# Output projection, post-norm and final store: last layer's closing half-block cut into two 256-column parts, and the mean of squares rescaled on ScalarE

A Trainium2 kernel in raw Bass, reviewed for correctness before it was run.

## The reference

~~~python
import math
import jax, jax.numpy as jnp
from jax import lax
import numpy as np
D_MODEL = 1024
BATCH = 1
SEQ = 256
DEPTH = 2
D_MIX = D_MODEL
DIFF_WIDTH = D_MIX // 2
DSA_WIDTH = D_MIX - DIFF_WIDTH
DIFF_HEADS = 4
DIFF_V_DIM = DIFF_WIDTH // DIFF_HEADS
DIFF_QK_DIM = DIFF_V_DIM // 2
DSA_HEADS = 4
DSA_HEAD_DIM = DSA_WIDTH // DSA_HEADS
IDX_HEADS = 8
IDX_DIM = 64
INDEX_TOPK = 256
ROPE_THETA = 500000.0
ROPE_FRACTION = 4
Q_BLOCK = 128
NORM_EPS = 1e-6
SUBLN_EPS = 1e-5
LN_EPS = 1e-6
SPLIT_SIZES = (
    DIFF_WIDTH, DIFF_WIDTH, DIFF_WIDTH, DIFF_WIDTH,
    DSA_WIDTH, DSA_WIDTH, DSA_WIDTH, DSA_WIDTH,
    IDX_HEADS * IDX_DIM, IDX_DIM, IDX_HEADS,
)
N_IN = sum(SPLIT_SIZES)
SPLIT_OFFSETS = [int(o) for o in np.cumsum(SPLIT_SIZES)[:-1]]
kernel_name = 'hybrid_diffattn_dsa_parallel_heads'
def rms_norm(x, w, eps):
    xf = x.astype(jnp.float32)
    y = xf * lax.rsqrt(jnp.mean(xf * xf, axis=-1, keepdims=True) + eps)
    return (y * w.astype(jnp.float32)).astype(x.dtype)
def layer_norm(x, w, b, eps):
    xf = x.astype(jnp.float32)
    mu = jnp.mean(xf, axis=-1, keepdims=True)
    xc = xf - mu
    y = xc * lax.rsqrt(jnp.mean(xc * xc, axis=-1, keepdims=True) + eps)
    return (y * w.astype(jnp.float32) + b.astype(jnp.float32)).astype(x.dtype)
def rope_tables(positions, head_dim):
    rot = head_dim // ROPE_FRACTION
    inv = ROPE_THETA ** (-jnp.arange(0, rot, 2, dtype=jnp.float32) / rot)
    ang = positions.astype(jnp.float32)[:, None] * inv[None, :]
    return jnp.cos(ang), jnp.sin(ang)
def apply_rope(x, cos, sin):
    half = cos.shape[-1]
    shape = (1, x.shape[1]) + (1,) * (x.ndim - 3) + (half,)
    c = cos.reshape(shape)
    s = sin.reshape(shape)
    xf = x.astype(jnp.float32)
    x1 = xf[..., :half]
    x2 = xf[..., half:2 * half]
    out = jnp.concatenate([x1 * c - x2 * s, x2 * c + x1 * s, xf[..., 2 * half:]], axis=-1)
    return out.astype(x.dtype)
def diff_attention(q, k, v, lam):
    b, s, h = q.shape[0], q.shape[1], q.shape[2]
    e = v.shape[-1]
    n_blocks = s // Q_BLOCK
    scale = DIFF_QK_DIM ** -0.5
    qf = q.astype(jnp.float32)
    kf = k.astype(jnp.float32)
    vf = v.astype(jnp.float32)
    kpos = jnp.arange(s)
    def block(i):
        qb = lax.dynamic_slice_in_dim(qf, i * Q_BLOCK, Q_BLOCK, axis=1)
        qpos = i * Q_BLOCK + jnp.arange(Q_BLOCK)
        sc = jnp.einsum('bqhcd,bkhcd->bhcqk', qb, kf) * scale
        causal = kpos[None, :] <= qpos[:, None]
        sc = jnp.where(causal, sc, -jnp.inf)
        p = jax.nn.softmax(sc, axis=-1)
        attn = p[:, :, 0] - lam * p[:, :, 1]
        return jnp.einsum('bhqk,bkhe->bqhe', attn, vf)
    out = lax.map(block, jnp.arange(n_blocks))
    return out.transpose(1, 0, 2, 3, 4).reshape(b, s, h, e)
def dsa_attention(q, k, v, qi, ki, wi):
    b, s, h, d = q.shape
    n_sel = min(INDEX_TOPK, s // 4)
    n_blocks = s // Q_BLOCK
    scale = DSA_HEAD_DIM ** -0.5
    qf = q.astype(jnp.float32)
    kf = k.astype(jnp.float32)
    vf = v.astype(jnp.float32)
    qif = qi.astype(jnp.float32)
    kif = ki.astype(jnp.float32)
    wif = wi.astype(jnp.float32)
    kpos = jnp.arange(s)
    gather = jax.vmap(lambda arr, idx: arr[idx])
    def block(i):
        start = i * Q_BLOCK
        qb = lax.dynamic_slice_in_dim(qf, start, Q_BLOCK, axis=1)
        qib = lax.dynamic_slice_in_dim(qif, start, Q_BLOCK, axis=1)
        wib = lax.dynamic_slice_in_dim(wif, start, Q_BLOCK, axis=1)
        qpos = start + jnp.arange(Q_BLOCK)
        logits = jnp.einsum('bqhd,bkd->bqhk', qib, kif)
        score = jnp.einsum('bqhk,bqh->bqk', jax.nn.relu(logits), wib)
        causal = kpos[None, :] <= qpos[:, None]
        score = jnp.where(causal[None], score, -jnp.inf)
        _, idx = lax.top_k(score, n_sel)
        valid = idx <= qpos[None, :, None]
        k_sel = gather(kf, idx)
        v_sel = gather(vf, idx)
        sc = jnp.einsum('bqhd,bqkhd->bhqk', qb, k_sel) * scale
        sc = jnp.where(valid[:, None], sc, -jnp.inf)
        p = jax.nn.softmax(sc, axis=-1)
        return jnp.einsum('bhqk,bqkhd->bqhd', p, v_sel)
    out = lax.map(block, jnp.arange(n_blocks))
    return out.transpose(1, 0, 2, 3, 4).reshape(b, s, h, d)
def hybrid_layer(x, ropes, pre_w, post_w, w_in, w_out, lq1, lk1, lq2, lk2,
                 subln_w, ikn_w, ikn_b, lambda_init):
    (cos_d, sin_d), (cos_s, sin_s), (cos_i, sin_i) = ropes
    b, s, _ = x.shape
    h = rms_norm(x, pre_w, NORM_EPS)
    proj = jnp.einsum('bsd,dn->bsn', h, w_in)
    dq, dk, dv, dg, sq, sk, sv, sg, iq, ik, iw = jnp.split(proj, SPLIT_OFFSETS, axis=-1)
    dq = apply_rope(dq.reshape(b, s, DIFF_HEADS, 2, DIFF_QK_DIM), cos_d, sin_d)
    dk = apply_rope(dk.reshape(b, s, DIFF_HEADS, 2, DIFF_QK_DIM), cos_d, sin_d)
    dv = dv.reshape(b, s, DIFF_HEADS, DIFF_V_DIM)
    f32 = jnp.float32
    lam = (jnp.exp(jnp.sum(lq1.astype(f32) * lk1.astype(f32)))
           - jnp.exp(jnp.sum(lq2.astype(f32) * lk2.astype(f32))) + lambda_init)
    oa = diff_attention(dq, dk, dv, lam)
    oa = rms_norm(oa, subln_w, SUBLN_EPS) * (1.0 - lambda_init)
    oa = oa.reshape(b, s, DIFF_WIDTH).astype(x.dtype) * jax.nn.silu(dg)
    sq = apply_rope(sq.reshape(b, s, DSA_HEADS, DSA_HEAD_DIM), cos_s, sin_s)
    sk = apply_rope(sk.reshape(b, s, DSA_HEADS, DSA_HEAD_DIM), cos_s, sin_s)
    sv = sv.reshape(b, s, DSA_HEADS, DSA_HEAD_DIM)
    iq = apply_rope(iq.reshape(b, s, IDX_HEADS, IDX_DIM), cos_i, sin_i)
    ik = apply_rope(layer_norm(ik, ikn_w, ikn_b, LN_EPS), cos_i, sin_i)
    iw = iw * (IDX_HEADS ** -0.5 * IDX_DIM ** -0.5)
    ob = dsa_attention(sq, sk, sv, iq, ik, iw)
    ob = ob.reshape(b, s, DSA_WIDTH).astype(x.dtype) * jax.nn.silu(sg)
    mix = jnp.concatenate([oa, ob], axis=-1)
    y = jnp.einsum('bsm,md->bsd', mix, w_out)
    return x + rms_norm(y, post_w, NORM_EPS)
def setup_inputs(seed: int = 0) -> dict:
    key = jax.random.key(seed)
    ks = jax.random.split(key, 14)
    nrm = jax.random.normal
    f32 = jnp.float32
    return {
        'x': nrm(ks[0], (BATCH, SEQ, D_MODEL), f32),
        'positions': jnp.arange(SEQ, dtype=jnp.int32),
        'pre_norm_w': 1.0 + 0.02 * nrm(ks[1], (DEPTH, D_MODEL), f32),
        'post_norm_w': 1.0 + 0.02 * nrm(ks[2], (DEPTH, D_MODEL), f32),
        'w_in': nrm(ks[3], (DEPTH, D_MODEL, N_IN), f32) * D_MODEL ** -0.5,
        'w_out': nrm(ks[4], (DEPTH, D_MIX, D_MODEL), f32) * D_MIX ** -0.5,
        'lambda_q1': 0.1 * nrm(ks[5], (DEPTH, DIFF_QK_DIM), f32),
        'lambda_k1': 0.1 * nrm(ks[6], (DEPTH, DIFF_QK_DIM), f32),
        'lambda_q2': 0.1 * nrm(ks[7], (DEPTH, DIFF_QK_DIM), f32),
        'lambda_k2': 0.1 * nrm(ks[8], (DEPTH, DIFF_QK_DIM), f32),
        'diff_subln_w': 1.0 + 0.02 * nrm(ks[9], (DEPTH, DIFF_V_DIM), f32),
        'idx_k_norm_w': 1.0 + 0.02 * nrm(ks[10], (DEPTH, IDX_DIM), f32),
        'idx_k_norm_b': 0.02 * nrm(ks[11], (DEPTH, IDX_DIM), f32),
    }
def reference(x, positions, pre_norm_w, post_norm_w, w_in, w_out, lambda_q1, lambda_k1,
              lambda_q2, lambda_k2, diff_subln_w, idx_k_norm_w, idx_k_norm_b):
    ropes = (rope_tables(positions, DIFF_QK_DIM),
             rope_tables(positions, DSA_HEAD_DIM),
             rope_tables(positions, IDX_DIM))
    h = x
    for layer in range(DEPTH):
        lambda_init = 0.8 - 0.6 * math.exp(-0.3 * layer)
        h = hybrid_layer(h, ropes, pre_norm_w[layer], post_norm_w[layer], w_in[layer],
                         w_out[layer], lambda_q1[layer], lambda_k1[layer], lambda_q2[layer],
                         lambda_k2[layer], diff_subln_w[layer], idx_k_norm_w[layer],
                         idx_k_norm_b[layer], lambda_init)
    return h
_drawn_inputs = setup_inputs
def setup_inputs(seed=0):
    import zlib
    import numpy as np
    out = dict(_drawn_inputs(seed))
    spreads = {}
    factors = {}
    for name, (base, spread) in spreads.items():
        noise = np.random.default_rng([zlib.crc32(name.encode()), seed]).standard_normal(out[name].shape)
        drawn = base * np.exp(spread * noise) if base else spread * noise
        out[name] = __import__('jax').numpy.asarray(drawn.astype(out[name].dtype))
    for name, factor in factors.items():
        out[name] = (out[name] * factor).astype(out[name].dtype)
    return out
~~~

## The kernel before

This version passed the check below.

Parts that the change does not touch are left out, as marked.

~~~python
from contextlib import ExitStack
import numpy as np
import concourse.bass as bass
from concourse import mybir
F32 = mybir.dt.float32
F32R = mybir.dt.float32r
I32 = mybir.dt.int32
ALU = mybir.AluOpType
ACT = mybir.ActivationFunctionType
AX = mybir.AxisListType
P = 128
DEPTH = 2
SEQ = 256
D_MODEL = 1024
WIDTH = 512
HEADS = 4
E = WIDTH // HEADS
DIFF_QK = E // 2
IDX_HEADS = 8
IDX_DIM = WIDTH // IDX_HEADS
N_IN = 9 * WIDTH + IDX_DIM + IDX_HEADS
TOPK = min(256, SEQ // 4)
ROPE_THETA = 500000.0
ROPE_FRACTION = 4
NORM_EPS, SUBLN_EPS, LN_EPS = 1e-6, 1e-5, 1e-6
BLOCKS = SEQ // P
KT = D_MODEL // P
FIRST_TILES = 2
WARM_UP = 7
HALF = KT // 2
PRE_N = DEPTH * KT + DEPTH
XT_N = PRE_N + KT * SEQ
NEG = -1e30
TAKEN = -3e38
TAKEN_ABOVE = -2e38
IQ, DG, TAIL, SG, DQ, DK, SQ, SK, DV, SV = range(10)
COLUMNS = [(8, WIDTH), (3, WIDTH), (9, IDX_DIM + IDX_HEADS), (7, WIDTH), (0, WIDTH), (1, WIDTH),
           (4, WIDTH), (5, WIDTH), (2, WIDTH), (6, WIDTH)]
CHUNKS = len(COLUMNS)
IN_UNITS = 2 * CHUNKS
UNITS = IN_UNITS + 4
GROUPS = BLOCKS * CHUNKS
RING = 4
assert UNITS % RING == 0
TAIL_GROUP, TAIL_BACK = BLOCKS * TAIL, BLOCKS * TAIL + 1
TAIL_N = COLUMNS[TAIL][1]
REST = [(c, b) for c in range(2, CHUNKS) for b in range(BLOCKS)]
def order(layer):
    return ([(0, 0), (0, 1), (1, 0), (1, 1)] if layer == 0 else [(0, 0), (1, 0), (0, 1), (1, 1)]) + REST
def place(layer, chunk, b):
    return order(layer).index((chunk, b))
HD = DIFF_QK // ROPE_FRACTION // 2
HS = E // ROPE_FRACTION // 2
NF = HD + HS
ROW = dict(lq1=DIFF_QK, lk1=DIFF_QK, lq2=DIFF_QK, lk2=DIFF_QK, ik_w=IDX_DIM, ik_b=IDX_DIM,
           post=D_MODEL, lam_init=1, one_minus=1)
AT = {}
for _name, _n in ROW.items():
    AT[_name] = (sum(ROW[x] for x in AT), sum(ROW[x] for x in AT) + _n)
ROW_N = sum(ROW.values())
T_IQ, T_IK, T_DQ, T_DK, T_SQ, T_PD0, T_PD1A = 4, 6, 7, 9, 11, 13, 14
T_SK, T_PD1B, T_MD0, T_PS0, T_MD1, T_PS1A, T_PS1B, T_MS0, T_MS1 = 15, 17, 18, 19, 20, 21, 22, 23, 24
T_USES = 25
S_IDX, S_DIFF0, S_DIFF1, S_DSA0, S_DSA1 = 0, 6, 8, 12, 13
S_USES = 15
# ... lines 66 to 70 left out
def build_trunk(nc, x, x_t, positions, freqs, rows, w_in, w_out, out):
    ctx = ExitStack()
    with ctx:
        def sb(name, shape, dt=F32):
            return ctx.enter_context(nc.sbuf_tensor(name, shape, dt))
        def pb(name, shape, dt=F32):
            return ctx.enter_context(nc.psum_tensor(name, shape, dt))
        def sem(name):
            return ctx.enter_context(nc.semaphore(name))
# ... lines 80 to 130 left out
        A = [pb("bank_a0", [P, WIDTH]), pb("bank_a1", [P, WIDTH])]
        S = [pb("bank_s0", [P, WIDTH]), pb("bank_s1", [P, WIDTH])]
        T = [pb("bank_t0", [P, WIDTH]), pb("bank_t1", [P, WIDTH])]
        O = [pb("bank_o0", [P, WIDTH]), pb("bank_o1", [P, WIDTH])]
        Y = [[A[1], A[0]], S]
# ... lines 136 to 155 left out
        x_ready = count("x_ready", 2 * BLOCKS, -2 * BLOCKS)
        out_landed = sem("out_landed")
        t_filled = count("t_filled", T_USES, -T_IQ)
        t_drained = count("t_drained", T_USES, -T_IQ)
# ... lines 160 to 164 left out
        o_squared = count("o_squared", 2)
        x_squared = count("x_squared", 2)
        y_squared = count("y_squared", 2 * BLOCKS)
        mean_ready = count("mean_ready", 2)
        rx_ready = count("rx_ready", 2)
        ry_ready = count("ry_ready", 2)
        ro_ready = count("ro_ready", 2)
        ik_var = count("ik_var", 1)
        ik_rstd = count("ik_rstd", 1)
        ik_ready = count("ik_ready", 1)
        h_hi_done = count("h_hi_done", 4, -4)
        h_lo_done = count("h_lo_done", 4, -4)
        rope_done = count("rope_done", 5)
        subln_ready = count("subln_ready", 1)
        combined = count("combined", 3)
        mixn_ready = count("mixn_ready", 4, 2)
        lam_summed = count("lam_summed", 1)
        lam_exped = count("lam_exped", 1)
        ident_ready = sem("ident_ready")
        neg_half_ready = sem("neg_half_ready")
        causal_ready = sem("causal_ready")
        angles_ready = sem("angles_ready")
        trig_ready = sem("trig_ready")
        pool_chain = count("pool_chain", POOL_STEPS)
        dve_chain = count("dve_chain", DVE_STEPS)
        pool_setup = sem("pool_setup")
        def chunk_width(u):
            return COLUMNS[u // 2][1] if u < IN_UNITS else WIDTH
        def unit(ring, u):
            return ring[:, u % RING, :, 0:chunk_width(u)]
        def weights(layer, u):
            if u < IN_UNITS:
                part, width = COLUMNS[u // 2]
                k0, c0, w = u % 2 * HALF * P, part * WIDTH, w_in
            else:
                width = WIDTH
                k0, c0, w = (u - IN_UNITS) // 2 * HALF * P, (u - IN_UNITS) % 2 * WIDTH, w_out
            return w[layer, k0:k0 + HALF * P, c0:c0 + width].rearrange("(k p) n -> p k n", p=P)
        def param(name):
            a, b = AT[name]
            return prm[:, a:b]
        def bank_of(layer, g):
            if layer == 0 and g in (2, 3):
                return S[g - 2]
            return A[(g if g < TAIL_BACK else g - 1) % 2]
        pre = xt[:, 0:DEPTH * KT].rearrange("p (l k) -> p l k", l=DEPTH)
        subln_in = xt[:, DEPTH * KT:PRE_N]
        def x_at(b, k):
            return PRE_N + ((k // FIRST_TILES * BLOCKS + b) * FIRST_TILES + k % FIRST_TILES) * P
        def tile(ring, k):
            return ring[:, 0, k:k + 1, :]
        def piece(ring, u, i):
            return ring[:, u, FIRST_TILES * i:FIRST_TILES * (i + 1), :]
# ... lines 218 to 222 left out
        def _(sp):
            cuts = [0, x_at(1, 0)] + [x_at(0, FIRST_TILES * q) for q in range(1, 4)] + [XT_N]
            def turned(i):
                sp.dma_start(xt[:, cuts[i]:cuts[i + 1]], x_t[:, cuts[i]:cuts[i + 1]]).then_inc(xt_landed[i], 16)
            turned(0)
            turned(1)
            turned(2)
            sp.dma_start(piece(raw, 0, 1), weights(0, 0)[:, FIRST_TILES:HALF, :]).then_inc(raw_landed[0].sem, 16)
            turned(3)
            sp.dma_start(piece(raw, 1, 0), weights(0, 1)[:, 0:FIRST_TILES, :]).then_inc(piece_landed, 16)
            sp.dma_start(pos_i[:, :], positions).then_inc(small_landed, 16)
            sp.dma_start(frq[:, :], freqs.to_broadcast([P, NF])).then_inc(small_landed, 16)
            turned(4)
            sp.dma_start(piece(raw, 1, 1), weights(0, 1)[:, FIRST_TILES:HALF, :]).then_inc(raw_landed[1].sem, 16)
            for u in range(2, RING):
                sp.dma_start(unit(raw, u), weights(0, u)).then_inc(raw_landed[u].sem, 16)
            for b in range(BLOCKS):
                sp.dma_start(xres[:, b, :], x[0, b * P:(b + 1) * P, :]).then_inc(x_landed[b], 16)
            sp.dma_start(prm[:, :], rows[0:1, :].to_broadcast([P, ROW_N])).then_inc(prm_landed.sem, 16)
            for layer in range(DEPTH):
                for u in range(UNITS - RING):
                    sp.wait_ge(lo_done.sem, lo_done.at(layer, u + 1))
                    sp.dma_start(unit(raw, u + RING), weights(layer, u + RING)).then_inc(raw_landed[u % RING].sem, 16)
                if layer < DEPTH - 1:
                    for u in range(RING):
                        sp.wait_ge(lo_done.sem, lo_done.at(layer, UNITS - RING + u + 1))
                        sp.dma_start(unit(raw, u), weights(layer + 1, u)).then_inc(raw_landed[u].sem, 16)
                    sp.wait_ge(y_read.sem, y_read.at(layer, 2))
                    sp.dma_start(prm[:, :], rows[layer + 1:layer + 2, :].to_broadcast([P, ROW_N])).then_inc(prm_landed.sem, 16)
            for b in range(BLOCKS):
                for n in range(2):
                    part = slice(n * WIDTH, (n + 1) * WIDTH)
                    sp.wait_ge(x_ready.sem, x_ready.at(DEPTH, 2 * b + n + 1))
                    sp.dma_start(out[0, b * P:(b + 1) * P, part], xres[:, b, part]).then_inc(out_landed, 16)
            sp.wait_ge(out_landed, 16 * 2 * BLOCKS)
        @block.tensor
        def _(pe):
            def turn_x(layer, b):
                for n in range(2):
                    pe.wait_ge(x_ready.sem, x_ready.at(layer, 2 * b + n + 1))
                    pe.wait_ge(t_drained.sem, t_drained.at(layer, 2 * b + n - 1))
                    for k in range(HALF):
                        at = (HALF * n + k) * P
                        mm = pe.transpose(T[n][:, k * P:(k + 1) * P], xres[:, b, at:at + P], ident[:, :])
                    mm.then_inc(t_filled.sem, 1)
            def body(layer):
                def bank_t(j):
                    if layer or j >= T_IQ + 2:
                        pe.wait_ge(t_drained.sem, t_drained.at(layer, j - 1))
                    return T[j % 2]
                def bank_s(j):
                    if j < 2:
                        pe.wait_ge(y_read.sem, y_read.at(layer, 0))
                    else:
                        pe.wait_ge(s_freed.sem, s_freed.at(layer, j - 1))
                    return S[j % 2]
                def turn(j, parts):
                    bank = bank_t(j)
                    for n, part in enumerate(parts):
                        mm = pe.transpose(bank[:, n * P:(n + 1) * P], part, ident[:, :])
                    mm.then_inc(t_filled.sem, 1)
                def turn_nat(j, slot, rope):
                    pe.wait_ge(rope_done.sem, rope_done.at(layer, rope))
# ... lines 286 to 306 left out
                def opening():
# ... lines 308 to 325 left out
                    for q in range(1, KT // FIRST_TILES):
# ... lines 327 to 343 left out
                        if last:
                            mm.then_inc(proj_done.sem, 1)
                        step(h_hi, w_lo, 1, ks)
                        pe.wait_ge(turned_lo, 2 * q + FIRST_TILES + 2)
                        mm = step(h_lo, w_hi, 1, ks, stop=True)
                        if q % 2:
                            mm.then_inc((proj_done if last else first_half_used).sem, 1)
                def first(g):
                    if layer == 0 and g < 4:
# ... lines 353 to 355 left out
                    else:
                        pe.wait_ge(proj_moved.sem, proj_moved.at(layer, g - 2 if g == TAIL_BACK + 1 else g - 1))
                    mm = part_of(g, 0)
                    if order(layer)[g][1] == 1:
                        mm.then_inc(first_half_used.sem, 1)
                def second(g):
                    part_of(g, 1).then_inc(proj_done.sem, 1)
                def tail_products():
                    bank = bank_of(layer, TAIL_GROUP)[0:TAIL_N, 0:SEQ]
                    pe.wait_ge(proj_moved.sem, proj_moved.at(layer, TAIL_GROUP - 1))
                    for half in range(2):
                        u = 2 * TAIL + half
                        pe.wait_ge(lo_done.sem, lo_done.at(layer, u + 1))
                        for i, (w, x) in enumerate(((w_hi, h_hi), (w_hi, h_lo), (w_lo, h_hi))):
                            for kk in range(HALF):
                                mm = pe.matmul(bank, unit(w, u)[:, kk, :], x[:, HALF * half + kk, :],
                                               start=half == 0 and i == 0 and kk == 0,
                                               stop=half == 1 and i == 2 and kk == HALF - 1)
                        mm.then_inc((first_half_used if half == 0 else proj_done).sem, 1)
                def tail_back():
                    pe.wait_ge(proj_moved.sem, proj_moved.at(layer, TAIL_GROUP + 1))
                    for b in range(BLOCKS):
                        mm = pe.transpose(bank_of(layer, TAIL_BACK)[:, b * TAIL_N:(b + 1) * TAIL_N],
                                          tail_t[:, b * P:(b + 1) * P], ident[0:TAIL_N, 0:TAIL_N])
                    mm.then_inc(proj_done.sem, 1)
                def index_logits(j, b, pairs):
                    banks, n = (bank_s(j), bank_s(j + 1)), P * (b + 1)
                    for i, pair in enumerate(pairs):
                        for odd in range(2):
# ... lines 385 to 387 left out
                            if i == len(pairs) - 1:
                                mm.then_inc(s_filled.sem, 1)
                def diff_scores(j, b, heads):
                    banks, n = (bank_s(j), bank_s(j + 1)), P * (b + 1)
                    for i, h in enumerate(heads):
                        for m in range(2):
# ... lines 394 to 396 left out
                            if i == len(heads) - 1:
                                mm.then_inc(s_filled.sem, 1)
                def dsa_scores(j, b, heads):
                    bank, n = bank_s(j), P * (b + 1)
                    for i, h in enumerate(heads):
                        mm = pe.matmul(bank[:, i * n:(i + 1) * n], sqT[:, h, b * P:(b + 1) * P],
                                       skT[:, h, 0:n], start=True, stop=True)
                    mm.then_inc(s_filled.sem, 1)
                def turn_probs(j, use, b, heads):
                    n = P * (b + 1)
                    turn(j, [pbuf[:, use % 4, i * n + t * P:i * n + (t + 1) * P] for i in range(heads) for t in range(b + 1)])
                def values(o, b, v, tiles, drained, moved):
                    pe.wait_ge(t_drained.sem, t_drained.at(layer, drained))
                    pe.wait_ge(proj_moved.sem, proj_moved.at(layer, moved))
                    pe.wait_ge(mixn_ready.sem, mixn_ready.at(layer, o - 1))
                    for h, parts in enumerate(tiles):
                        for t, part in enumerate(parts):
                            mm = pe.matmul(O[o % 2][:, h * E:(h + 1) * E], part, v[:, t, h * E:(h + 1) * E],
                                           start=(t == 0), stop=(t == len(parts) - 1))
                    mm.then_inc(o_filled.sem, 1)
                def slot(i, n):
                    return pT[:, i, n * P:(n + 1) * P]
                def turn_mix(j, i, o):
                    pe.wait_ge(mixn_ready.sem, mixn_ready.at(layer, o + 1))
                    turn(j, [mixn[:, i, k * P:(k + 1) * P] for k in range(HALF)])
                def out_part(half, b, n):
                    x_hi, x_lo = (m_hi, m_lo) if half == 0 else (h_hi, h_lo)
                    u, tok = IN_UNITS + 2 * half + n, slice(b * P, (b + 1) * P)
                    bank = Y[b][n][:, :]
                    pe.wait_ge(lo_done.sem, lo_done.at(layer, u + 1))
                    for i, (x, w) in enumerate(((x_hi, w_hi), (x_lo, w_hi), (x_hi, w_lo))):
                        for kk in range(HALF):
                            mm = pe.matmul(bank, x[:, kk, tok], w[:, u % RING, kk, :], start=half == 0 and i == 0 and kk == 0,
                                           stop=half == 1 and i == 2 and kk == HALF - 1)
                    return mm
                if layer == 0:
                    opening()
                else:
                    first(0)
                    second(0)
                    first(1)
                    turn_x(layer, 1)
                    second(1)
                for g in range(2, TAIL_GROUP):
                    first(g)
                    second(g)
                tail_products()
                first(6)
                tail_back()
                second(6)
                turn_nat(T_IQ, 0, 1)
                first(7)
# ... lines 449 to 516 left out
                out_part(1, 0, 0)
                out_part(1, 0, 1).then_inc(y_done.sem, 1)
                pe.wait_ge(t_drained.sem, t_drained.at(layer, T_MD1 + 1))
                out_part(0, 1, 0).then_inc(out_unit_used.sem, 1)
# ... lines 521 to 524 left out
                if layer < DEPTH - 1:
                    turn_x(layer + 1, 0)
                out_part(1, 1, 1).then_inc(y_done.sem, 1)
            pe.wait_ge(warm_ready, 1)
            for _ in range(WARM_UP):
# ... lines 530 to 534 left out
        def _(act):
            def split_hi(layer, u):
                if u >= RING:
# ... lines 538 to 540 left out
                    else:
                        last = TAIL_GROUP if v // 2 == TAIL else place(layer, v // 2, 1)
                        act.wait_ge(proj_done.sem, proj_done.at(layer, last + 1))
                act.wait_ge(raw_landed[u % RING].sem, raw_landed[u % RING].at(layer, 16 * (u // RING + 1)))
                act.activation(unit(w_hi, u), unit(raw, u), ACT.Copy).then_inc(hi_done.sem, 1)
            def x_hi(layer, b):
                for n in range(2):
                    j = 2 * b + n
# ... lines 549 to 551 left out
            def square_x(layer, b):
# ... lines 553 to 556 left out
                act.activation(nat[:, b, :, :].rearrange("p a n -> p (a n)"), xres[:, b, :], ACT.Square,
                               accum_out=ms_x[:, b:b + 1]).then_inc(x_squared.sem, 1)
            def turned_tile(b, k):
                return act.activation(h_hi[:, k, b * P:(b + 1) * P], xt[:, x_at(b, k):x_at(b, k) + P], ACT.Copy, scale=pre[:, 0, k:k + 1])
# ... lines 561 to 567 left out
            def body(layer):
                def move(g):
# ... lines 570 to 581 left out
                    dst = {DG: gate[:, b, 0, :], SG: gate[:, b, 1, :], DV: v_diff[:, b, :],
                           SV: v_dsa[:, b, :], IQ: nat[:, 0, b, :], DQ: nat[:, 1, b, :], DK: nat[:, 0, b, :],
                           SQ: nat[:, 1, b, :], SK: nat[:, 0, b, :]}[chunk]
                    if g == place(layer, 0, b):
                        act.wait_ge(rx_ready.sem, rx_ready.at(layer, b + 1))
                    act.activation(dst, bank_of(layer, g)[:, 0:width], ACT.Silu if chunk in (DG, SG) else ACT.Copy,
                                   scale=rx[:, b:b + 1]).then_inc(proj_moved.sem, 1)
                def relu(j):
                    act.wait_ge(s_filled.sem, s_filled.at(layer, j + 1))
                    if j >= 4:
                        act.wait_ge(idx_used.sem, idx_used.at(layer, j - 3))
                    act.activation(pbuf[:, j % 4, :], S[j % 2][:, :], ACT.Relu).then_inc(s_freed.sem, 1)
                def exps(j, b, n_rows):
                    n, r = P * (b + 1), 4 * (j % 4)
                    act.wait_ge(s_freed.sem, s_freed.at(layer, j + 1))
                    for i in range(n_rows):
                        terms = pbuf[:, j % 4, i * n:(i + 1) * n]
                        ins = act.activation(terms, terms, ACT.Exp, scale=-1.0,
                                             bias=neg_max[:, r + i:r + i + 1], accum_out=sums[:, r + i:r + i + 1])
                    ins.then_inc(exps_done.sem, 1)
                def square_o(b):
                    act.wait_ge(o_filled.sem, o_filled.at(layer, b + 1))
                    for h in range(HEADS):
                        ins = act.activation(mixn[:, b, h * E:(h + 1) * E], O[b][:, h * E:(h + 1) * E], ACT.Square,
                                             accum_out=ms_o[:, HEADS * b + h:HEADS * b + h + 1])
                    ins.then_inc(o_squared.sem, 1)
                def square_y(b, n):
                    if (b, n) == (1, 0):
                        act.wait_ge(out_unit_used.sem, out_unit_used.at(layer, 3))
                    else:
                        act.wait_ge(y_done.sem, y_done.at(layer, b + 1))
                    act.activation(nat[:, b, n, :], Y[b][n][:, :], ACT.Square,
                                   accum_out=ep[:, 2 * b + n:2 * b + n + 1]).then_inc(y_squared.sem, 1)
                act.wait_ge(y_done.sem, y_done.at(layer, 0))
                split_hi(layer, 3)
                if layer == 0:
                    square_x(layer, 0)
                square_x(layer, 1)
                if layer == 0:
                    act.wait_ge(angles_ready, 1)
                    act.activation(trig[:, 4:6, :], trig[:, 2:4, :], ACT.Sin).then_inc(trig_ready, 1)
                move(0)
                if layer:
                    x_hi(layer, 1)
                move(1)
                split_hi(layer, 4)
                if layer == 0:
                    split_hi(layer, 5)
                move(2)
                if layer:
                    split_hi(layer, 5)
# ... lines 633 to 704 left out
            act.wait_ge(tile_landed[1], 16)
            act.activation(tile(w_hi, 1), tile(raw, 1), ACT.Copy).then_inc(tile_hi[1], 1)
            act.wait_ge(xt_landed[2], 16)
            turned(0, 1)
            act.wait_ge(raw_landed[0].sem, 16)
            act.activation(piece(w_hi, 0, 1), piece(raw, 0, 1), ACT.Copy).then_inc(hi_done.sem, 1)
            turned(1, 1)
            act.wait_ge(xt_landed[3], 16)
            turned(0, 2)
            act.wait_ge(piece_landed, 16)
            act.activation(piece(w_hi, 1, 0), piece(raw, 1, 0), ACT.Copy).then_inc(piece_hi, 1)
            turned(1, 2)
            act.wait_ge(xt_landed[4], 16)
            turned(0, 3)
            act.wait_ge(raw_landed[1].sem, 16)
            act.activation(piece(w_hi, 1, 1), piece(raw, 1, 1), ACT.Copy).then_inc(hi_done.sem, 1)
            turned(1, 3)
            split_hi(0, 2)
# ... lines 723 to 725 left out
        def _(dve):
            steps = [0]
            def split_lo(layer, u):
                dve.wait_ge(hi_done.sem, hi_done.at(layer, u + 1))
                dve.tensor_tensor(unit(w_lo, u), unit(raw, u), unit(w_hi, u).bitcast(F32), ALU.subtract).then_inc(lo_done.sem, 1)
            def drain_x(layer, b):
                for n in range(2):
# ... lines 733 to 745 left out
            def body(layer):
# ... lines 747 to 750 left out
                def settle():
                    dve.wait_ge(dve_chain.sem, dve_chain.at(layer, steps[0]))
                def link(ins):
                    mark(ins)
                    settle()
                def drain(j, dst, scale=None):
                    dve.wait_ge(t_filled.sem, t_filled.at(layer, j + 1))
                    if scale is None:
# ... lines 759 to 761 left out
                    ins.then_inc(t_drained.sem, 1)
                def drain_pair(j, dst, scale=None):
                    for n in range(2):
                        drain(j + n, dst[:, 2 * n:2 * n + 2, :].rearrange("p f t -> p (f t)"), scale)
                def drain_mix(j, dst_hi, dst_lo, b, weight=None):
                    dve.wait_ge(t_filled.sem, t_filled.at(layer, j + 1))
                    part = (slice(None), slice(0, HALF), slice(b * P, (b + 1) * P))
# ... lines 769 to 837 left out
                def combine(j, b, n_heads, kept_at):
# ... lines 839 to 845 left out
                    for i in range(n_heads):
                        p0 = pbuf[:, j % 4, i * n:(i + 1) * n]
                        p1 = pbuf[:, j % 4 + 1, i * n:(i + 1) * n]
                        ins = dve.scalar_tensor_tensor(out=p0, in0=p1, scalar=inv[:, r + 4 + i:r + 5 + i], in1=p0, op0=ALU.mult, op1=ALU.add)
                        if i < n_heads - 1:
                            mark(ins)
                    ins.then_inc(combined.sem, 1)
                def gated(o, scalars):
                    b, mixer = o % 2, o // 2
                    for h in range(HEADS):
                        part = slice(h * E, (h + 1) * E)
                        ins = dve.scalar_tensor_tensor(out=mixn[:, b, part], in0=O[b][:, part], scalar=scalars[h],
                                                       in1=gate[:, b, mixer, part], op0=ALU.mult, op1=ALU.mult)
                    ins.then_inc(mixn_ready.sem, 1)
                def gate_diff(b):
                    dve.wait_ge(ro_ready.sem, ro_ready.at(layer, b + 1))
                    gated(b, [ro[:, HEADS * b + h:HEADS * b + h + 1] for h in range(HEADS)])
                def gate_dsa(b):
                    for use in ((12,), (13, 14))[b]:
                        r, n = 4 * (use % 4), 4 if b == 0 else 2
                        mark(dve.reciprocal(inv[:, r:r + n], sums[:, r:r + n]))
                    settle()
                    dve.wait_ge(o_filled.sem, o_filled.at(layer, 3 + b))
                    gated(2 + b, [inv[:, (h if b == 0 else 4 * (1 + h // 2) + h % 2):][:, 0:1] for h in range(HEADS)])
                def weight_y(b):
                    for n in range(2):
                        dve.wait_ge(y_squared.sem, y_squared.at(layer, 2 * b + n + 1))
                        part = slice(n * WIDTH, (n + 1) * WIDTH)
                        ins = dve.tensor_tensor(y_w[:, b, part], Y[b][n][:, :], param("post")[:, part], ALU.mult)
                    ins.then_inc(y_read.sem, 1)
                def residual(b):
                    dve.wait_ge(y_read.sem, y_read.at(layer, b + 1))
                    dve.wait_ge(ry_ready.sem, ry_ready.at(layer, b + 1))
                    for n in range(2):
                        part = slice(n * WIDTH, (n + 1) * WIDTH)
                        dve.scalar_tensor_tensor(out=xres[:, b, part], in0=y_w[:, b, part], scalar=ry[:, b:b + 1],
                                                 in1=xres[:, b, part], op0=ALU.mult, op1=ALU.add).then_inc(x_ready.sem, 1)
                split_lo(layer, 3)
                if layer:
                    drain_x(layer, 1)
                split_lo(layer, 4)
                dve.wait_ge(prm_landed.sem, prm_landed.at(layer, 16))
                lam_a, lam_b = pbuf[:, 0, 0:DIFF_QK], pbuf[:, 0, DIFF_QK:2 * DIFF_QK]
                mark(dve.tensor_tensor_reduce(lam_a, param("lq1"), param("lk1"), 1.0, 0.0, ALU.mult, ALU.add, lam_s[:, 0:1]))
                dve.tensor_tensor_reduce(lam_b, param("lq2"), param("lk2"), 1.0, 0.0, ALU.mult, ALU.add, lam_s[:, 1:2]).then_inc(lam_summed.sem, 1)
                split_lo(layer, 5)
                split_lo(layer, 6)
                split_lo(layer, 7)
                split_lo(layer, 8)
                index_key()
                drain_pair(T_IQ, iqT)
                split_lo(layer, 9)
                drain(T_IK, ikT[:, :])
# ... lines 899 to 973 left out
            dve.nop().then_inc(out_unit_used.sem, out_unit_used.before)
            dve.nop().then_inc(y_done.sem, y_done.before)
            dve.nop().then_inc(y_read.sem, y_read.before)
            dve.nop().then_inc(mixn_ready.sem, mixn_ready.before)
# ... lines 978 to 989 left out
            def low_weights(k):
                dve.wait_ge(tile_hi[k], 1)
                dve.tensor_tensor(tile(w_lo, k), tile(raw, k), tile(w_hi, k).bitcast(F32), ALU.subtract).then_inc(tile_lo, 1)
            def low_piece(u, i):
                return dve.tensor_tensor(piece(w_lo, u, i), piece(raw, u, i), piece(w_hi, u, i).bitcast(F32), ALU.subtract)
            low_first(0, 0)
            dve.wait_ge(tile_landed[0], 16)
            dve.tensor_copy(tile(w_hi, 0), tile(raw, 0)).then_inc(tile_hi[0], 1)
            low_weights(0)
            low_first(0, 1)
# ... lines 1000 to 1018 left out
        def _(pool):
            steps, setup = [0], [0]
            def root_x(layer, b):
                pool.wait_ge(x_squared.sem, x_squared.at(layer, b + 1))
                mean = ep[:, 4 + b:5 + b]
                pool.tensor_scalar(mean, ms_x[:, b:b + 1], 1.0 / D_MODEL, NORM_EPS, ALU.mult, ALU.add).then_inc(mean_ready.sem, 1)
                pool.wait_ge(mean_ready.sem, mean_ready.at(layer, b + 1))
                pool.tensor_tensor(rx[:, b:b + 1], mean, neg_half[:, 0:1], ALU.pow).then_inc(rx_ready.sem, 1)
            def settle_setup(ins):
                setup[0] += 1
# ... lines 1029 to 1058 left out
            def body(layer):
                steps[0] = 0
                def link(ins):
                    steps[0] += 1
                    ins.then_inc(pool_chain.sem, 1)
                    pool.wait_ge(pool_chain.sem, pool_chain.at(layer, steps[0]))
                def inverse_root(dst, src, floor, tmp, signal):
                    link(pool.tensor_tensor(tmp, src, floor, ALU.add))
                    pool.tensor_tensor(dst, tmp, neg_half[:, 0:dst.free_size()], ALU.pow).then_inc(signal.sem, 1)
                def rope(chunk, heads, half, table):
# ... lines 1069 to 1074 left out
                    cos, sin, c, s = (a.rearrange("p (g d) -> p g d", d=2 * half)
                                      for a in (tab[:, table, :], tab[:, table + 1, :], rt[:, 0, :], rt[:, 1, :]))
                    link(pool.tensor_tensor(c, v[:, :, 0:2 * half], cos, ALU.mult))
                    link(pool.tensor_tensor(s[:, :, 0:half], v[:, :, half:2 * half], sin[:, :, 0:half], ALU.mult))
                    link(pool.tensor_tensor(s[:, :, half:2 * half], v[:, :, 0:half], sin[:, :, half:2 * half], ALU.mult))
                    pool.tensor_tensor(v[:, :, 0:2 * half], c, s, ALU.add).then_inc(rope_done.sem, 1)
                if layer:
                    root_x(layer, 1)
                else:
                    rotary_tables()
                rope(IQ, IDX_HEADS, HD, 0)
                pool.wait_ge(prm_landed.sem, prm_landed.at(layer, 16))
                pool.tensor_scalar(subln, subln_in[:, layer:layer + 1], param("one_minus"), E ** 0.5, ALU.mult, ALU.mult).then_inc(subln_ready.sem, 1)
                pool.wait_ge(ik_var.sem, ik_var.at(layer, 1))
                link(pool.tensor_scalar(ik_e, ik_mv[:, 1:4:2], LN_EPS, None, ALU.add))
                pool.tensor_tensor(ik_r, ik_e, neg_half[:, 0:2], ALU.pow).then_inc(ik_rstd.sem, 1)
                rope(DQ, 2 * HEADS, HD, 0)
                rope(DK, 2 * HEADS, HD, 0)
                rope(SQ, HEADS, HS, 2)
                rope(SK, HEADS, HS, 2)
                for b in range(BLOCKS):
                    pool.wait_ge(o_squared.sem, o_squared.at(layer, b + 1))
                    part = slice(HEADS * b, HEADS * (b + 1))
                    pool.wait_ge(combined.sem, combined.at(layer, 1 + 2 * b))
                    inverse_root(ro[:, part], ms_o[:, part], sum_sq[:, part], ep[:, 8 + 4 * b:12 + 4 * b], ro_ready)
                for b in range(BLOCKS):
                    part, mean = ep[:, 2 * b:2 * b + 1], ep[:, 6 + b:7 + b]
                    pool.wait_ge(y_squared.sem, y_squared.at(layer, 2 * b + 1))
                    link(pool.tensor_scalar(part, part, 1.0 / D_MODEL, NORM_EPS, ALU.mult, ALU.add))
                    pool.wait_ge(y_squared.sem, y_squared.at(layer, 2 * b + 2))
                    link(pool.tensor_scalar(mean, ep[:, 2 * b + 1:2 * b + 2], 1.0 / D_MODEL, part, ALU.mult, ALU.add))
                    pool.tensor_tensor(ry[:, b:b + 1], mean, neg_half[:, 0:1], ALU.pow).then_inc(ry_ready.sem, 1)
                if layer < DEPTH - 1:
                    root_x(layer + 1, 0)
                assert steps[0] == POOL_STEPS, steps[0]
            settle_setup(pool.memset(ident[:, :], 0.0))
            pool.affine_select(out=ident[:, :], in_=ident[:, :], compare_op=ALU.not_equal, fill=1.0,
                               base=0, pattern=[[-1, P]], channel_multiplier=1).then_inc(ident_ready, 1)
            pool.memset(neg_half, -0.5).then_inc(neg_half_ready, 1)
            settle_setup(pool.memset(causal[:, :], 0.0))
            pool.affine_select(out=causal[:, P:SEQ], in_=causal[:, P:SEQ], compare_op=ALU.is_ge, fill=NEG,
                               base=0, pattern=[[-1, P]], channel_multiplier=1).then_inc(causal_ready, 1)
            rotary_angles()
            root_x(0, 0)
            root_x(0, 1)
            for layer in range(DEPTH):
                body(layer)
DVE_STEPS = 81
POOL_STEPS = 22
def kernel(x, positions, pre_norm_w, post_norm_w, w_in, w_out, lambda_q1, lambda_k1, lambda_q2, lambda_k2,
           diff_subln_w, idx_k_norm_w, idx_k_norm_b):
    import math
    import concourse.bacc as bacc
    from concourse.bass_utils import run_bass_kernel_spmd
    freqs = np.concatenate([np.float32(ROPE_THETA) ** (-np.arange(0, 2 * n, 2, dtype=np.float32) / np.float32(2 * n))
                            for n in (HD, HS)]).astype(np.float32)[None, :]
    init = [0.8 - 0.6 * math.exp(-0.3 * layer) for layer in range(DEPTH)]
    consts = np.array([[v, 1.0 - v] for v in init], np.float32)
    f = np.ascontiguousarray
# ... lines 1134 to 1142 left out
    args = [nc.dram_tensor(f"in_{name}", a.shape, mybir.dt.from_np(a.dtype), kind="ExternalInput").ap() for name, a in arrays.items()]
    result = nc.dram_tensor("out", (1, SEQ, D_MODEL), F32, kind="ExternalOutput").ap()
# ... lines 1145 to 1148 left out
~~~

## The change

The tail of the last layer runs serially: the last 512-column matmul group, its squares, the weighting, the residual and the store. The change cuts that group into two 256-column groups in separate PSUM banks (`S[1]` and the now idle `T[1]`), so that squaring, weighting and store of the first part overlap the work on the second. ScalarE now applies the 1/D_MODEL factor inside the Square through `scale=D_MODEL ** -0.5`. The Pool engine then only adds the partial means and epsilon before taking the inverse root.

~~~diff
--- before.py
+++ after.py
@@ -25,8 +25,11 @@
 NORM_EPS, SUBLN_EPS, LN_EPS = 1e-6, 1e-5, 1e-6
 BLOCKS = SEQ // P
 KT = D_MODEL // P
 FIRST_TILES = 2
+SPLIT = WIDTH // 2
+CUTS = (slice(0, WIDTH), slice(WIDTH, D_MODEL))
+LAST_CUTS = (slice(0, WIDTH), slice(WIDTH, WIDTH + SPLIT), slice(WIDTH + SPLIT, D_MODEL))
 WARM_UP = 7
 HALF = KT // 2
 PRE_N = DEPTH * KT + DEPTH
 XT_N = PRE_N + KT * SEQ
@@ -179,16 +182,19 @@
         combined = count("combined", 3)
         mixn_ready = count("mixn_ready", 4, 2)
         lam_summed = count("lam_summed", 1)
         lam_exped = count("lam_exped", 1)
+        y_split = sem("y_split")
         ident_ready = sem("ident_ready")
         neg_half_ready = sem("neg_half_ready")
         causal_ready = sem("causal_ready")
         angles_ready = sem("angles_ready")
         trig_ready = sem("trig_ready")
         pool_chain = count("pool_chain", POOL_STEPS)
         dve_chain = count("dve_chain", DVE_STEPS)
         pool_setup = sem("pool_setup")
+        ends = (S[1], T[1])
+        last_ms = st[:, 153:154]
         def chunk_width(u):
             return COLUMNS[u // 2][1] if u < IN_UNITS else WIDTH
         def unit(ring, u):
             return ring[:, u % RING, :, 0:chunk_width(u)]
@@ -249,13 +255,13 @@
                         sp.dma_start(unit(raw, u), weights(layer + 1, u)).then_inc(raw_landed[u].sem, 16)
                     sp.wait_ge(y_read.sem, y_read.at(layer, 2))
                     sp.dma_start(prm[:, :], rows[layer + 1:layer + 2, :].to_broadcast([P, ROW_N])).then_inc(prm_landed.sem, 16)
             for b in range(BLOCKS):
-                for n in range(2):
-                    part = slice(n * WIDTH, (n + 1) * WIDTH)
+                cuts = LAST_CUTS if b == 1 else CUTS
+                for n, part in enumerate(cuts):
                     sp.wait_ge(x_ready.sem, x_ready.at(DEPTH, 2 * b + n + 1))
                     sp.dma_start(out[0, b * P:(b + 1) * P, part], xres[:, b, part]).then_inc(out_landed, 16)
-            sp.wait_ge(out_landed, 16 * 2 * BLOCKS)
+            sp.wait_ge(out_landed, 16 * (len(CUTS) + len(LAST_CUTS)))
         @block.tensor
         def _(pe):
             def turn_x(layer, b):
                 for n in range(2):
@@ -421,14 +427,20 @@
                     turn(j, [mixn[:, i, k * P:(k + 1) * P] for k in range(HALF)])
                 def out_part(half, b, n):
                     x_hi, x_lo = (m_hi, m_lo) if half == 0 else (h_hi, h_lo)
                     u, tok = IN_UNITS + 2 * half + n, slice(b * P, (b + 1) * P)
-                    bank = Y[b][n][:, :]
+                    split = layer == DEPTH - 1 and (b, n) == (1, 1)
                     pe.wait_ge(lo_done.sem, lo_done.at(layer, u + 1))
-                    for i, (x, w) in enumerate(((x_hi, w_hi), (x_lo, w_hi), (x_hi, w_lo))):
-                        for kk in range(HALF):
-                            mm = pe.matmul(bank, x[:, kk, tok], w[:, u % RING, kk, :], start=half == 0 and i == 0 and kk == 0,
-                                           stop=half == 1 and i == 2 and kk == HALF - 1)
+                    for j, bank in enumerate(ends if split else Y[b][n:n + 1]):
+                        width = SPLIT if split else WIDTH
+                        part = slice(j * width, (j + 1) * width)
+                        for i, (x, w) in enumerate(((x_hi, w_hi), (x_lo, w_hi), (x_hi, w_lo))):
+                            for kk in range(HALF):
+                                mm = pe.matmul(bank[:, 0:width], x[:, kk, tok], w[:, u % RING, kk, part],
+                                               start=half == 0 and i == 0 and kk == 0,
+                                               stop=half == 1 and i == 2 and kk == HALF - 1)
+                        if split and half == 1 and j == 0:
+                            mm.then_inc(y_split, 1)
                     return mm
                 if layer == 0:
                     opening()
                 else:
@@ -605,14 +617,23 @@
                         ins = act.activation(mixn[:, b, h * E:(h + 1) * E], O[b][:, h * E:(h + 1) * E], ACT.Square,
                                              accum_out=ms_o[:, HEADS * b + h:HEADS * b + h + 1])
                     ins.then_inc(o_squared.sem, 1)
                 def square_y(b, n):
+                    def square(bank, width, total, at=0):
+                        act.activation(nat[:, b, n, at:at + width], bank[:, 0:width], ACT.Square, scale=D_MODEL ** -0.5,
+                                       accum_out=total).then_inc(y_squared.sem, 1)
+                    total = ep[:, 2 * b + n:2 * b + n + 1]
+                    if layer == DEPTH - 1 and (b, n) == (1, 1):
+                        act.wait_ge(y_split, 1)
+                        square(ends[0], SPLIT, total)
+                        act.wait_ge(y_done.sem, y_done.at(layer, 2))
+                        square(ends[1], SPLIT, last_ms, SPLIT)
+                        return
                     if (b, n) == (1, 0):
                         act.wait_ge(out_unit_used.sem, out_unit_used.at(layer, 3))
                     else:
                         act.wait_ge(y_done.sem, y_done.at(layer, b + 1))
-                    act.activation(nat[:, b, n, :], Y[b][n][:, :], ACT.Square,
-                                   accum_out=ep[:, 2 * b + n:2 * b + n + 1]).then_inc(y_squared.sem, 1)
+                    square(Y[b][n], WIDTH, total)
                 act.wait_ge(y_done.sem, y_done.at(layer, 0))
                 split_hi(layer, 3)
                 if layer == 0:
                     square_x(layer, 0)
@@ -867,18 +888,25 @@
                     settle()
                     dve.wait_ge(o_filled.sem, o_filled.at(layer, 3 + b))
                     gated(2 + b, [inv[:, (h if b == 0 else 4 * (1 + h // 2) + h % 2):][:, 0:1] for h in range(HEADS)])
                 def weight_y(b):
-                    for n in range(2):
-                        dve.wait_ge(y_squared.sem, y_squared.at(layer, 2 * b + n + 1))
-                        part = slice(n * WIDTH, (n + 1) * WIDTH)
-                        ins = dve.tensor_tensor(y_w[:, b, part], Y[b][n][:, :], param("post")[:, part], ALU.mult)
+                    def weigh(bank, part):
+                        return dve.tensor_tensor(y_w[:, b, part], bank[:, 0:part.stop - part.start], param("post")[:, part], ALU.mult)
+                    dve.wait_ge(y_squared.sem, y_squared.at(layer, 2 * b + 1))
+                    weigh(Y[b][0], slice(0, WIDTH))
+                    if layer == DEPTH - 1 and b == 1:
+                        dve.wait_ge(y_squared.sem, y_squared.at(layer, 4))
+                        weigh(ends[0], slice(WIDTH, WIDTH + SPLIT))
+                        dve.wait_ge(y_squared.sem, y_squared.at(layer, 5))
+                        ins = weigh(ends[1], slice(WIDTH + SPLIT, D_MODEL))
+                    else:
+                        dve.wait_ge(y_squared.sem, y_squared.at(layer, 2 * b + 2))
+                        ins = weigh(Y[b][1], slice(WIDTH, D_MODEL))
                     ins.then_inc(y_read.sem, 1)
                 def residual(b):
                     dve.wait_ge(y_read.sem, y_read.at(layer, b + 1))
                     dve.wait_ge(ry_ready.sem, ry_ready.at(layer, b + 1))
-                    for n in range(2):
-                        part = slice(n * WIDTH, (n + 1) * WIDTH)
+                    for part in (LAST_CUTS if layer == DEPTH - 1 and b == 1 else CUTS):
                         dve.scalar_tensor_tensor(out=xres[:, b, part], in0=y_w[:, b, part], scalar=ry[:, b:b + 1],
                                                  in1=xres[:, b, part], op0=ALU.mult, op1=ALU.add).then_inc(x_ready.sem, 1)
                 split_lo(layer, 3)
                 if layer:
@@ -1097,17 +1125,22 @@
                     part = slice(HEADS * b, HEADS * (b + 1))
                     pool.wait_ge(combined.sem, combined.at(layer, 1 + 2 * b))
                     inverse_root(ro[:, part], ms_o[:, part], sum_sq[:, part], ep[:, 8 + 4 * b:12 + 4 * b], ro_ready)
                 for b in range(BLOCKS):
-                    part, mean = ep[:, 2 * b:2 * b + 1], ep[:, 6 + b:7 + b]
-                    pool.wait_ge(y_squared.sem, y_squared.at(layer, 2 * b + 1))
-                    link(pool.tensor_scalar(part, part, 1.0 / D_MODEL, NORM_EPS, ALU.mult, ALU.add))
-                    pool.wait_ge(y_squared.sem, y_squared.at(layer, 2 * b + 2))
-                    link(pool.tensor_scalar(mean, ep[:, 2 * b + 1:2 * b + 2], 1.0 / D_MODEL, part, ALU.mult, ALU.add))
+                    totals = [ep[:, 2 * b:2 * b + 1], ep[:, 2 * b + 1:2 * b + 2]]
+                    if layer == DEPTH - 1 and b == 1:
+                        totals.append(last_ms)
+                    mean = ep[:, 6 + b:7 + b]
+                    for n, total in enumerate(totals):
+                        pool.wait_ge(y_squared.sem, y_squared.at(layer, 2 * b + n + 1))
+                        if n == 0:
+                            link(pool.tensor_scalar(mean, total, NORM_EPS, None, ALU.add))
+                        else:
+                            link(pool.tensor_tensor(mean, total, mean, ALU.add))
                     pool.tensor_tensor(ry[:, b:b + 1], mean, neg_half[:, 0:1], ALU.pow).then_inc(ry_ready.sem, 1)
                 if layer < DEPTH - 1:
                     root_x(layer + 1, 0)
-                assert steps[0] == POOL_STEPS, steps[0]
+                assert steps[0] == POOL_STEPS + (layer == DEPTH - 1), steps[0]
             settle_setup(pool.memset(ident[:, :], 0.0))
             pool.affine_select(out=ident[:, :], in_=ident[:, :], compare_op=ALU.not_equal, fill=1.0,
                                base=0, pattern=[[-1, P]], channel_multiplier=1).then_inc(ident_ready, 1)
             pool.memset(neg_half, -0.5).then_inc(neg_half_ready, 1)
~~~

## The check

The check is the build for the chip, then a run in the instruction-level simulator with its race detector on. The run must end, and the outputs must be finite and agree with the reference within bounds. The ways it can end:

A. it passes
B. a data race: two accesses to the same memory (SBUF, PSUM or DRAM) that nothing orders, a PSUM bank conflict among them
C. a semaphore race: a wait that different increments can meet, or an increment or clear that is not ordered with a wait and can change what the wait sees
D. deadlock or hang: instructions wait on each other for ever, whether the build finds the cycle, the simulator stops, or the run times out
E. NaN or inf turns up in an output or on the way
F. wrong values: finite, but they differ from the reference by more than the check allows
G. a read of memory that was never written or still holds another tile's data, or an access out of bounds
H. the build refuses the kernel: no space, an operand or instruction that the hardware rules do not allow, or a check of the builder such as low-precision accumulation
I. the chip stops the program with an error

## The review, before the run

**Bank `T[1]`, the new tenant.** This is the main risk.
- The last transpose use of `T[1]` is `T_MS0` = 23, since `T_MS1` = 24 goes to `T[0]`. DVE drains use 23 into the block-0 operands that `out_part(1, 0, 0)` multiplies, so PE must already have waited for that drain.
- `out_part(0, 1, 1)`, the first new writer of `T[1]`, must lie in the hidden lines after the shown `out_part(0, 1, 0)`, so it comes later in PE order.
- `turn_x(layer + 1, 0)` would use `T[1]`, but it is guarded by `layer < DEPTH - 1`, while the split needs `layer == DEPTH - 1`.

**Accumulation groups.** For each `j`, `start` is set only at half 0, `i == 0`, `kk == 0`. `S[1]` and `T[1]` are separate banks, so neither start clears the other's written bits. Between the halves PE writes only `S[0]` and `T[0]`, at most.

**Who reads the ends.**
- ACT reads `S[1]` after `y_split`, which sits on the last `j == 0` matmul of half 1. PE is then writing `T[1]`, another bank.
- ACT reads `T[1]` after `y_done` 2, which sits on the returned last matmul.
- DVE reads `S[1]` after `y_squared` 4 and `T[1]` after 5, so it never shares a bank with ACT's read.

**Counts in the last layer.**
- `y_squared` has 4 per layer as its base, and the last layer raises it five times. ACT raises 1 to 5 in order. DVE waits for 1, 2, 3, 4, 5, and Pool waits at `2 * b + n + 1`, also 1 to 5. No later layer uses the base.
- `x_ready`: layer 0 gives 4, the last layer 2 + 3. SP waits for 5, 6, then 7, 8, 9, matching the order of `LAST_CUTS`.
- `out_landed`: five stores, 80, and the wait is 16 * (2 + 3) = 80.
- `pool_chain`: ropes 15, index key 1, inverse roots 2, mean links 4 make 22. The last layer adds one, 23, and the assertion allows it. Its last wait is for 22 + 23 = 45, which is met.
- `out_unit_used` and `y_done` still get one increment each from a split `out_part` call, on the last matmul of the second part.

**Indices.**
- `w[:, u % RING, kk, part]` takes columns 0:256 and 256:512 of the unit for output columns 512:1024. `weigh` uses 512:768 and 768:1024 to match.
- `Y[b][n:n + 1]` slices a list in both rows.
- SP rebinds `cuts`, which `turned` closes over, but every `turned` call has already been issued.

**Numerics.** The scale is 1/32, so squares are scaled by exactly 2^-10. The sum `(t0 + eps) + t1` has the order of the old code, so layer 0 should round as before and layer 1's top-k selection sees the same inputs. In the last layer only the summation grouping of one block changes.

**Pool scratch.** `mean` at `ep[:, 6 + b]` is written one link earlier than before. The previous layer's reader (`ry`) is ordered through `ry_ready`, the residual, the next layer's matmuls and `y_squared`. The in-place `tensor_tensor(mean, total, mean, ...)` follows a `link` wait.

**SBUF reuse.** `nat[:, 1, 1, 0:256]` and `256:512` lie inside the region that the old square wrote. `xres` parts are disjoint, so a store of one part does not meet the residual of the next.

**Deadlock.** PE does not wait on any reader between the two parts. ACT's `y_split` wait is met before its `y_done` wait. DVE and Pool wait on ACT, and DVE also on Pool's `ry_ready`.

**Least trusted place.** `last_ms = st[:, 153:154]`. The allocation and layout of `st` are not shown. If it were 153 columns wide this would be out of bounds, and if column 153 belonged to another statistic it would be a race or a wrong value. The change leaves the allocation alone, which suggests a spare column. The value is written by `accum_out` before Pool reads it after `y_squared` 5, so it is not read uninitialised.

Chances: A 88%, B 4%, C 1%, D 1%, E 0.5%, F 2%, G 1.5%, H 1.5%, I 0.5%.
Forecast: A

## The result

The version passed the check. It also gave the right result on a Trainium2 chip.

## An earlier try

An earlier version of this change failed with a data race:

~~~text
PsumBankConflict: PSUM bank conflict (core 0): Activation READ(bank_s1) and the earlier DVE READ(bank_s1) both use PSUM bank 3, partitions 0-31, and nothing orders them: the earlier instruction is DVE instruction #451 and engine Activation is only synchronized with DVE instructions through #449. Two engines may not access one 2048-byte PSUM bank within the same 32-partition quadrant at the same time, reads included and whether or not their bytes overlap (here partitions 0-127 on DVE and 0-127 on Activation): the bank is one single-ported RAM per partition and the hardware does not arbitrate. On trn2 the NEFF runs to completion and NRT reports TRAINIUM_NC_ERROR_TYPE_PSUM_COLLISION (NRT_EXEC_COMPLETED_WITH_ERR, code 1004), a colliding read can return corrupted data and a colliding Activation or DVE write is mostly dropped; measured for every pairing of a PE write, an Activation read or write and a DVE read or write in one block, clean across quadrants and across banks. Order the two with a semaphore wait, or put them on different banks. (neuron-cc's scheduler fences such pairs, in a pass concourse does not run; Tile serializes the accesses to each PSUM bank.)
[cut]
~~~

From that version to this one:

~~~diff
--- before.py
+++ after.py
@@ -612,27 +612,27 @@
                                              bias=neg_max[:, r + i:r + i + 1], accum_out=sums[:, r + i:r + i + 1])
                     ins.then_inc(exps_done.sem, 1)
                 def square_o(b):
                     act.wait_ge(o_filled.sem, o_filled.at(layer, b + 1))
                     for h in range(HEADS):
                         ins = act.activation(mixn[:, b, h * E:(h + 1) * E], O[b][:, h * E:(h + 1) * E], ACT.Square,
                                              accum_out=ms_o[:, HEADS * b + h:HEADS * b + h + 1])
                     ins.then_inc(o_squared.sem, 1)
                 def square_y(b, n):
-                    def square(bank, width, total):
-                        act.activation(nat[:, b, n, 0:width], bank[:, 0:width], ACT.Square, scale=D_MODEL ** -0.5,
+                    def square(bank, width, total, at=0):
+                        act.activation(nat[:, b, n, at:at + width], bank[:, 0:width], ACT.Square, scale=D_MODEL ** -0.5,
                                        accum_out=total).then_inc(y_squared.sem, 1)
                     total = ep[:, 2 * b + n:2 * b + n + 1]
                     if layer == DEPTH - 1 and (b, n) == (1, 1):
                         act.wait_ge(y_split, 1)
                         square(ends[0], SPLIT, total)
                         act.wait_ge(y_done.sem, y_done.at(layer, 2))
-                        square(ends[1], SPLIT, last_ms)
+                        square(ends[1], SPLIT, last_ms, SPLIT)
                         return
                     if (b, n) == (1, 0):
                         act.wait_ge(out_unit_used.sem, out_unit_used.at(layer, 3))
                     else:
                         act.wait_ge(y_done.sem, y_done.at(layer, b + 1))
                     square(Y[b][n], WIDTH, total)
                 act.wait_ge(y_done.sem, y_done.at(layer, 0))
                 split_hi(layer, 3)
                 if layer == 0:
@@ -888,21 +888,21 @@
                     settle()
                     dve.wait_ge(o_filled.sem, o_filled.at(layer, 3 + b))
                     gated(2 + b, [inv[:, (h if b == 0 else 4 * (1 + h // 2) + h % 2):][:, 0:1] for h in range(HEADS)])
                 def weight_y(b):
                     def weigh(bank, part):
                         return dve.tensor_tensor(y_w[:, b, part], bank[:, 0:part.stop - part.start], param("post")[:, part], ALU.mult)
                     dve.wait_ge(y_squared.sem, y_squared.at(layer, 2 * b + 1))
                     weigh(Y[b][0], slice(0, WIDTH))
                     if layer == DEPTH - 1 and b == 1:
-                        dve.wait_ge(y_split, 1)
+                        dve.wait_ge(y_squared.sem, y_squared.at(layer, 4))
                         weigh(ends[0], slice(WIDTH, WIDTH + SPLIT))
-                        dve.wait_ge(y_done.sem, y_done.at(layer, 2))
+                        dve.wait_ge(y_squared.sem, y_squared.at(layer, 5))
                         ins = weigh(ends[1], slice(WIDTH + SPLIT, D_MODEL))
                     else:
                         dve.wait_ge(y_squared.sem, y_squared.at(layer, 2 * b + 2))
                         ins = weigh(Y[b][1], slice(WIDTH, D_MODEL))
                     ins.then_inc(y_read.sem, 1)
                 def residual(b):
                     dve.wait_ge(y_read.sem, y_read.at(layer, b + 1))
                     dve.wait_ge(ry_ready.sem, ry_ready.at(layer, b + 1))
                     for part in (LAST_CUTS if layer == DEPTH - 1 and b == 1 else CUTS):
~~~

## Which parts matter

Each of these was run through the same check:

- the change without its part at lines 253 to 430 (from `for n in range(2):`) of the kernel before: deadlocked ("DeadlockException: Deadlock detected! / simulate(): machine quiescent with 12 timeline(s) still parked — deadlock: /   core 0 I-162: parked on SemWait { wait: SyncWait { sync_type: semaphore, id: 132, ant_name: Some("x_ready"), wait_mode: sem_ge_imm, wait_value: Some(7), wait_reg: None }, receive_overhead_ns: 0 }")
- the change without its part at lines 609 to 614 (from `if (b, n) == (1, 0):`) of the kernel before: deadlocked ("DeadlockException: Deadlock detected! / simulate(): machine quiescent with 8 timeline(s) still parked — deadlock: /   core 0 I-162: parked on SemWait { wait: SyncWait { sync_type: semaphore, id: 132, ant_name: Some("x_ready"), wait_mode: sem_ge_imm, wait_value: Some(7), wait_reg: None }, receive_overhead_ns: 0 }")
- the change without its part at lines 871 to 880 (from `for n in range(2):`) of the kernel before: deadlocked ("DeadlockException: Deadlock detected! / simulate(): machine quiescent with 5 timeline(s) still parked — deadlock: /   core 0 I-166: parked on SemWait { wait: SyncWait { sync_type: semaphore, id: 132, ant_name: Some("x_ready"), wait_mode: sem_ge_imm, wait_value: Some(9), wait_reg: None }, receive_overhead_ns: 0 }")

## Why

The change holds because each new hand-off whose code is printed has a wait on the right event, and every changed producer changed together with its consumers.

**ACT and DVE on the end banks.** Both engines read `S[1]` and `T[1]`: ACT squares them, DVE weighs them.
- ACT raises `y_squared` on each square, and DVE waits `dve.wait_ge(y_squared.sem, y_squared.at(layer, 4))` before `S[1]` and `at(layer, 5)` before `T[1]`. Each DVE read therefore follows ACT's read of the same bank.
- The earlier try had DVE wait on `y_split` and `y_done`, the events that release ACT too. The tool reported a `PsumBankConflict` between "Activation READ(bank_s1) and the earlier DVE READ(bank_s1)". Both waits proved that PE had finished, but neither ordered the two readers.
- That try also wrote both squares to `nat[:, b, n, 0:width]`. The later version moves the second by `at`. The printed message does not say whether that overlap would have been reported.

**Two banks, not two halves of one.** Both column groups open in half 0 and close in half 1. The Trainium skill's page "PSUM — Partial Sum Buffer" says a starting matmul clears the written bits of the whole bank in the quadrants it writes. With both parts in `S[1]`, the second start would have cleared the first part's bits, and the first part's first half-1 product would have overwritten its half-0 sum. ACT's read of the first part would also have met PE's writes of the second. Not run.

**Signals from PE.** `y_split` sits on the last half-1 matmul of `j == 0`, and `y_done` on the returned matmul, the last of `j == 1`. With the PE and SP parts left out, nothing raises `y_split`. ACT stops in `square_y(1, 1)` before the fourth `y_squared`, and DVE's `weight_y(1)` waits for that fourth count. `residual(1)` needs the `y_read` that `weight_y(1)` raises, so SP parks on `x_ready` at 7, its first store of block 1. The printed message shows only the wait on `x_ready` at 7; that it is SP's, and the chain behind it, are read from the code.

**Counts.**
- `y_squared` rises five times in the last layer. With the ACT part left out it rises four times, while DVE and Pool wait for a fifth. `residual(1)` again does not start, and SP parks at 7.
- `x_ready` rises 2 + 3 times in the last layer. With the DVE part left out, block 1 raises it only twice and DVE moves on. SP, following `LAST_CUTS`, waits for 9, which nothing raises.
- The fifth counts do not collide with a following layer's base, because the split happens only when `layer == DEPTH - 1`.
- `out_landed` receives five stores, 80, and the wait is 16 * (2 + 3) = 80.
- `pool_chain` takes 22 + 23 steps, and the assertion was widened to match.

**Numerics.** `D_MODEL ** -0.5` is exactly 1/32, so Square yields squares scaled by 2^-10. Pool dropped its own `1.0 / D_MODEL` from the means of these squares. The two edits are a pair: keeping both factors, or neither, would scale the mean wrongly in both layers. Not run; the run without the ACT part hung before any comparison.

**Not settled.** The wait that orders PE's first write to `T[1]` after the drain of use 23 is not among the printed lines, nor is the layout of `st` around column 153. The pass shows that the detector found no unordered access and the outputs agreed; it does not show which line secures either. No run isolates the Pool part.

## On a chip

The stated run on a Trainium2 chip gave the right result, which shows correct values on that run. By the Trainium skill's page "PSUM — Partial Sum Buffer", a bank collision on the chip needs accesses that really overlap in time, so the absence of an unordered pair rests on the race detector rather than on one good chip run. Nothing shown says whether the split shortens the tail on the chip.

## The review in hindsight

The forecast was right. The deciding step was "DVE reads `S[1]` after `y_squared` 4 and `T[1]` after 5, so it never shares a bank with ACT's read", which is exactly where the earlier try failed. The counts of five for `y_squared` and 2 + 3 for `x_ready` match what the left-out runs show: take one side away and SP parks at 7 or 9. The 80 for `out_landed` agrees with the code; none of the left-out runs reached that wait.

Two statements rest on lines that are left out: "PE must already have waited for that drain" and "Between the halves PE writes only `S[0]` and `T[0]`". The first is worded as an inference from what the operands need; the use numbers and the guard on `turn_x` make the second likely, as far as transposes go, but it is stated without saying so. The accumulation argument needs the second: separate banks keep one group's start from clearing the other's bits, but any other PE write into `S[1]` or `T[1]` between the halves could still spoil an open sum.

The review named `st[:, 153:154]` as least trusted and said plainly that its layout was not visible, which was fair.

## What to carry to other kernels

When two engines read the same PSUM bank within the same 32-partition quadrant, a signal from the writer releases both and orders neither; make the second reader wait, directly or through another engine's signal, for the first reader's completion, since read against read also conflicts. When one work item is cut into more pieces, recount every semaphore it raises on every engine, because a producer left at the old count can hang the kernel, and a consumer left at the old count can go ahead before the last piece is done. If the pieces are accumulation groups open at the same time in the same quadrants, and each has its own start, give each its own bank, because a start clears the written bits of the whole bank in the quadrants it writes.
